# Attention stage: drain semaphore recounted without the decay-row turns, with ordered placeholder increments and adjusted waits on PE and DVE

A Trainium2 kernel in raw Bass, reviewed for correctness before it was run.

## The reference

~~~python
import jax, jax.numpy as jnp
from jax import lax
import numpy as np
D_MODEL = 1024
BATCH = 1
SEQ = 1024
DEPTH = 2
HEAD_DIM = 64
N_HEADS = D_MODEL // HEAD_DIM
N_HEADS_A = N_HEADS // 2
N_HEADS_B = N_HEADS - N_HEADS_A
N_HEADS_C = N_HEADS
IDX_HEADS = 16
IDX_DIM = 64
TOPK_MAX = 256
DIL_PATTERNS = ((128, 1), (512, 4), (2048, 16))
Q_BLOCK = 128
D_FF = 2816
CONV_WIDTH = 3
P_DIM = 256
ROPE_THETA = 10000.0
EPS = 1e-6
N_EVEN = (DEPTH + 1) // 2
N_ODD = DEPTH // 2
EVEN_SPLITS = (N_HEADS_A * HEAD_DIM,) * 3 + (N_HEADS_A,) + (N_HEADS_B * HEAD_DIM,) * 3 + (IDX_HEADS * IDX_DIM, IDX_DIM, IDX_HEADS)
WIN_EVEN = int(sum(EVEN_SPLITS))
WIN_ODD = 3 * N_HEADS_C * HEAD_DIM
kernel_name = "fox_dsa_dilated_hybrid_trunk"
def rmsnorm(x, g):
    xf = x.astype(jnp.float32)
    y = xf * lax.rsqrt(jnp.mean(xf * xf, axis=-1, keepdims=True) + EPS)
    return (y * g.astype(jnp.float32)).astype(x.dtype)
def rope(x, pos):
    half = x.shape[-1] // 2
    inv_freq = ROPE_THETA ** (-jnp.arange(half, dtype=jnp.float32) / half)
    ang = pos.astype(jnp.float32)[:, None] * inv_freq[None, :]
    cos = jnp.cos(ang)[None, :, None, :]
    sin = jnp.sin(ang)[None, :, None, :]
    xf = x.astype(jnp.float32)
    x1, x2 = xf[..., :half], xf[..., half:]
    return jnp.concatenate([x1 * cos - x2 * sin, x2 * cos + x1 * sin], axis=-1).astype(x.dtype)
def fox_attention(q, k, v, log_f):
    B, S, H, D = q.shape
    scale = D ** -0.5
    c = jnp.cumsum(log_f, axis=1).transpose(0, 2, 1)
    kpos = jnp.arange(S)
    def block(i):
        t0 = i * Q_BLOCK
        qb = lax.dynamic_slice_in_dim(q, t0, Q_BLOCK, axis=1)
        cb = lax.dynamic_slice_in_dim(c, t0, Q_BLOCK, axis=2)
        s = jnp.einsum('bqhd,bkhd->bhqk', qb, k, preferred_element_type=jnp.float32) * scale
        s = s + cb[..., :, None] - c[..., None, :]
        qpos = t0 + jnp.arange(Q_BLOCK)
        causal = kpos[None, :] <= qpos[:, None]
        prob = jax.nn.softmax(jnp.where(causal[None, None], s, -jnp.inf), axis=-1)
        return jnp.einsum('bhqk,bkhd->bqhd', prob.astype(v.dtype), v)
    out = lax.map(block, jnp.arange(S // Q_BLOCK))
    return out.transpose(1, 0, 2, 3, 4).reshape(B, S, H, D)
def dsa_attention(q, k, v, q_idx, k_idx, w_idx, topk):
    B, S, H, D = q.shape
    scale = D ** -0.5
    kpos = jnp.arange(S)
    gather = jax.vmap(lambda arr, idx: arr[idx])
    def block(i):
        t0 = i * Q_BLOCK
        qpos = t0 + jnp.arange(Q_BLOCK)
        qi = lax.dynamic_slice_in_dim(q_idx, t0, Q_BLOCK, axis=1)
        wi = lax.dynamic_slice_in_dim(w_idx, t0, Q_BLOCK, axis=1).astype(jnp.float32)
        qb = lax.dynamic_slice_in_dim(q, t0, Q_BLOCK, axis=1)
        logits = jnp.einsum('bqhd,bkd->bqhk', qi, k_idx, preferred_element_type=jnp.float32)
        score = jnp.einsum('bqh,bqhk->bqk', wi, jax.nn.relu(logits))
        visible = kpos[None, :] <= qpos[:, None]
        score = jnp.where(visible[None], score, -jnp.inf)
        _, sel = lax.top_k(score, topk)
        valid = sel <= qpos[None, :, None]
        ks = gather(k, sel)
        vs = gather(v, sel)
        s = jnp.einsum('bqhd,bqkhd->bhqk', qb, ks, preferred_element_type=jnp.float32) * scale
        s = jnp.where(valid[:, None], s, -jnp.inf)
        prob = jax.nn.softmax(s, axis=-1)
        return jnp.einsum('bhqk,bqkhd->bqhd', prob.astype(v.dtype), vs)
    out = lax.map(block, jnp.arange(S // Q_BLOCK))
    return out.transpose(1, 0, 2, 3, 4).reshape(B, S, H, D)
def dilated_window(q, k, v, window, dil):
    B, S, H, D = q.shape
    span = window // dil
    unit = dil * Q_BLOCK
    s_pad = -(-S // unit) * unit
    n_chunk = s_pad // unit
    scale = D ** -0.5
    def to_sub(x):
        x = jnp.pad(x, ((0, 0), (0, s_pad - S), (0, 0), (0, 0)))
        x = x.reshape(B, s_pad // dil, dil, H, D).transpose(0, 2, 1, 3, 4)
        return x.reshape(B, dil, n_chunk, Q_BLOCK, H, D)
    def with_prev(x):
        prev = jnp.pad(x, ((0, 0), (0, 0), (1, 0), (0, 0), (0, 0), (0, 0)))[:, :, :-1]
        return jnp.concatenate([prev, x], axis=3)
    qs = to_sub(q)
    kk = with_prev(to_sub(k))
    vv = with_prev(to_sub(v))
    s = jnp.einsum('brcqhd,brckhd->brchqk', qs, kk, preferred_element_type=jnp.float32) * scale
    qi = jnp.arange(Q_BLOCK)[:, None]
    kj = jnp.arange(2 * Q_BLOCK)[None, :]
    dist = qi + Q_BLOCK - kj
    band = (dist >= 0) & (dist <= span)
    before_start = (jnp.arange(n_chunk) == 0)[:, None, None] & (kj < Q_BLOCK)[None]
    mask = band[None] & ~before_start
    s = jnp.where(mask[None, None, :, None], s, -jnp.inf)
    m = jnp.max(s, axis=-1, keepdims=True)
    e = jnp.exp(s - m)
    den = jnp.sum(e, axis=-1)
    o = jnp.einsum('brchqk,brckhd->brcqhd', e, vv.astype(jnp.float32)) / den.transpose(0, 1, 2, 4, 3)[..., None]
    lse = (m[..., 0] + jnp.log(den)).transpose(0, 1, 2, 4, 3)
    o = o.reshape(B, dil, s_pad // dil, H, D).transpose(0, 2, 1, 3, 4).reshape(B, s_pad, H, D)[:, :S]
    lse = lse.reshape(B, dil, s_pad // dil, H).transpose(0, 2, 1, 3).reshape(B, s_pad, H)[:, :S]
    return o, lse
def dilated_attention(q, k, v):
    outs, lses = [], []
    for window, dil in DIL_PATTERNS:
        o, lse = dilated_window(q, k, v, window, dil)
        outs.append(o)
        lses.append(lse)
    alpha = jax.nn.softmax(jnp.stack(lses, axis=0), axis=0)
    return jnp.einsum('pbsh,pbshd->bshd', alpha, jnp.stack(outs, axis=0)).astype(q.dtype)
def even_mixer(h, w_in, b_f, qn_a, kn_a, qn_b, kn_b, w_out):
    B, S, _ = h.shape
    pos = jnp.arange(S)
    topk = min(TOPK_MAX, S // 4)
    proj = h @ w_in
    cuts = [int(c) for c in np.cumsum(EVEN_SPLITS)[:-1]]
    qa, ka, va, fa, qb, kb, vb, qi, ki, wi = jnp.split(proj, cuts, axis=-1)
    heads = lambda t, n: t.reshape(B, S, n, HEAD_DIM)
    qa = rmsnorm(heads(qa, N_HEADS_A), qn_a)
    ka = rmsnorm(heads(ka, N_HEADS_A), kn_a)
    log_f = jax.nn.log_sigmoid(fa.astype(jnp.float32) + b_f.astype(jnp.float32))
    out_a = fox_attention(qa, ka, heads(va, N_HEADS_A), log_f)
    qb = rope(rmsnorm(heads(qb, N_HEADS_B), qn_b), pos)
    kb = rope(rmsnorm(heads(kb, N_HEADS_B), kn_b), pos)
    qi = rope(qi.reshape(B, S, IDX_HEADS, IDX_DIM), pos) * (IDX_DIM ** -0.5)
    ki = rope(ki[:, :, None, :], pos)[:, :, 0, :]
    wi = wi * (IDX_HEADS ** -0.5)
    out_b = dsa_attention(qb, kb, heads(vb, N_HEADS_B), qi, ki, wi, topk)
    merged = jnp.concatenate([out_a.reshape(B, S, -1), out_b.reshape(B, S, -1)], axis=-1)
    return merged @ w_out
def odd_mixer(h, w_in, qn_c, kn_c, w_out):
    B, S, _ = h.shape
    pos = jnp.arange(S)
    q, k, v = jnp.split(h @ w_in, 3, axis=-1)
    q = rope(rmsnorm(q.reshape(B, S, N_HEADS_C, HEAD_DIM), qn_c), pos)
    k = rope(rmsnorm(k.reshape(B, S, N_HEADS_C, HEAD_DIM), kn_c), pos)
    v = v.reshape(B, S, N_HEADS_C, HEAD_DIM)
    return dilated_attention(q, k, v).reshape(B, S, -1) @ w_out
def causal_dwconv(x, w, b):
    c = x.shape[-1]
    y = lax.conv_general_dilated(x, w[:, None, :].astype(x.dtype), window_strides=(1,),
                                 padding=[(CONV_WIDTH - 1, 0)],
                                 dimension_numbers=('NWC', 'WIO', 'NWC'),
                                 feature_group_count=c)
    return y + b
def conv_ffn(h, w_gate, w_up, conv_w, conv_b, w_down):
    g = causal_dwconv(h @ w_gate, conv_w, conv_b)
    return (jax.nn.gelu(g) * (h @ w_up)) @ w_down
def setup_inputs(seed: int = 0) -> dict:
    key = jax.random.key(seed)
    ks = jax.random.split(key, 24)
    f32 = jnp.float32
    nrm = lambda k, shape, sc: jax.random.normal(k, shape, f32) * sc
    gain = lambda k, shape: 1.0 + 0.05 * jax.random.normal(k, shape, f32)
    return {
        "x": nrm(ks[0], (BATCH, SEQ, D_MODEL), 1.0),
        "p": nrm(ks[1], (DEPTH, BATCH, SEQ, P_DIM), 1.0),
        "norm_mix": gain(ks[2], (DEPTH, D_MODEL)),
        "w_in_even": nrm(ks[3], (N_EVEN, D_MODEL, WIN_EVEN), D_MODEL ** -0.5),
        "b_forget": 3.0 + 0.5 * jax.random.normal(ks[4], (N_EVEN, N_HEADS_A), f32),
        "q_norm_a": gain(ks[5], (N_EVEN, HEAD_DIM)),
        "k_norm_a": gain(ks[6], (N_EVEN, HEAD_DIM)),
        "q_norm_b": gain(ks[7], (N_EVEN, HEAD_DIM)),
        "k_norm_b": gain(ks[8], (N_EVEN, HEAD_DIM)),
        "w_in_odd": nrm(ks[9], (N_ODD, D_MODEL, WIN_ODD), D_MODEL ** -0.5),
        "q_norm_c": gain(ks[10], (N_ODD, HEAD_DIM)),
        "k_norm_c": gain(ks[11], (N_ODD, HEAD_DIM)),
        "w_out": nrm(ks[12], (DEPTH, D_MODEL, D_MODEL), 0.5 * D_MODEL ** -0.5),
        "norm_ffn": gain(ks[13], (DEPTH, D_MODEL)),
        "w_gate": nrm(ks[14], (DEPTH, D_MODEL, D_FF), D_MODEL ** -0.5),
        "w_up": nrm(ks[15], (DEPTH, D_MODEL, D_FF), D_MODEL ** -0.5),
        "conv_w": nrm(ks[16], (DEPTH, CONV_WIDTH, D_FF), CONV_WIDTH ** -0.5),
        "conv_b": nrm(ks[17], (DEPTH, D_FF), 0.02),
        "w_down": nrm(ks[18], (DEPTH, D_FF, D_MODEL), 0.5 * D_FF ** -0.5),
        "norm_ple": gain(ks[19], (DEPTH, D_MODEL)),
        "w_ple_gate": nrm(ks[20], (DEPTH, D_MODEL, D_MODEL), D_MODEL ** -0.5),
        "w_ple_proj": nrm(ks[21], (DEPTH, P_DIM, D_MODEL), 0.5 * P_DIM ** -0.5),
    }
def reference(x, p, norm_mix, w_in_even, b_forget, q_norm_a, k_norm_a, q_norm_b, k_norm_b,
              w_in_odd, q_norm_c, k_norm_c, w_out, norm_ffn, w_gate, w_up, conv_w, conv_b,
              w_down, norm_ple, w_ple_gate, w_ple_proj):
    for i in range(DEPTH):
        h = rmsnorm(x, norm_mix[i])
        j = i // 2
        if i % 2 == 0:
            x = x + even_mixer(h, w_in_even[j], b_forget[j], q_norm_a[j], k_norm_a[j],
                               q_norm_b[j], k_norm_b[j], w_out[i])
        else:
            x = x + odd_mixer(h, w_in_odd[j], q_norm_c[j], k_norm_c[j], w_out[i])
        h = rmsnorm(x, norm_ffn[i])
        x = x + conv_ffn(h, w_gate[i], w_up[i], conv_w[i], conv_b[i], w_down[i])
        gate = jax.nn.sigmoid(rmsnorm(x, norm_ple[i]) @ w_ple_gate[i])
        x = x + gate * (p[i] @ w_ple_proj[i])
    return x
_drawn_inputs = setup_inputs
def setup_inputs(seed=0):
    import zlib
    import numpy as np
    out = dict(_drawn_inputs(seed))
    spreads = {}
    factors = {'norm_mix': 4.154,
     'q_norm_a': 8.0,
     'k_norm_a': 8.0,
     'q_norm_b': 8.0,
     'k_norm_b': 8.0,
     'q_norm_c': 8.0,
     'k_norm_c': 8.0,
     'conv_b': 6.852,
     'norm_ple': 8.0}
    for name, (base, spread) in spreads.items():
        noise = np.random.default_rng([zlib.crc32(name.encode()), seed]).standard_normal(out[name].shape)
        drawn = base * np.exp(spread * noise) if base else spread * noise
        out[name] = __import__('jax').numpy.asarray(drawn.astype(out[name].dtype))
    for name, factor in factors.items():
        out[name] = (out[name] * factor).astype(out[name].dtype)
    return out
~~~

## The kernel before

This version failed with a semaphore race:

~~~text
SemaphoreRace: DVE (I-3419) increments semaphore 117:l0foxa_drained from 2 to 3 and is not ordered after PE (I-3891)'s wait for it >= 1, which can be met by DVE (I-3415) (incremented it to 1) and also by this update: on hardware the wait may pass after either.
~~~

Parts that the change does not touch are left out, as marked.

~~~python
from contextlib import ExitStack
import numpy as np
import concourse.bass as bass
from concourse import mybir
ALU = mybir.AluOpType
ACT = mybir.ActivationFunctionType
AX_X = mybir.AxisListType.X
F32 = mybir.dt.float32
F32R = mybir.dt.float32r
BF16 = mybir.dt.bfloat16
I32 = mybir.dt.int32
P = 128
D = 1024
SEQ = 1024
NT = SEQ // P
KD = D // P
HD = 64
FF = 2816
NFB = FF // P
PD = 256
IDXH = 16
TOPK = 256
TSEL = TOPK // P
EPS = 1e-6
NEG = -1e30
DIL = ((128, 1), (512, 4), (2048, 16))
SCALE = HD ** -0.5
QA, KA, QB, KB_, QI = (512 * n for n in range(5))
TAIL = 4096
F_AT, KI_AT, WI_AT = TAIL, TAIL + 8, TAIL + 72
TAILW = 88
EVEN_SRC = [0, 512, 1544, 2056, 3080, 3592, 1024, 2568]
EVEN_VALUES = (6, 7)
ODD_VALUES = (4, 5)
def host_tables():
# ... lines 36 to 46 left out
    fold = np.concatenate([np.tile(np.eye(HD), (2, 1)), np.zeros((P, HD))], 1)
# ... lines 48 to 56 left out
class Stage:
# ... lines 58 to 60 left out
    def __enter__(self):
        self.ctx.__enter__()
        return self
    def __exit__(self, *a):
        return self.ctx.__exit__(*a)
    def sb(self, name, shape, dt=F32):
        return self.ctx.enter_context(self.nc.sbuf_tensor(f"{self.name}_{name}", shape, dt))
    def ps(self, name, shape, dt=F32):
        return self.ctx.enter_context(self.nc.psum_tensor(f"{self.name}_{name}", shape, dt))
    def sem(self, name):
        self.used.append(self.nc.alloc_semaphore(f"{self.name}_{name}"))
        return self.used[-1]
    def block(self):
        return self.ctx.enter_context(self.nc.Block())
def recycle(nc):
    nc.clear_and_free_semaphores(list(Stage.used))
    Stage.used.clear()
    nc.all_engine_barrier()
def transpose_stage(nc, name, src, hi, lo, ident, kb, gain=None):
# ... lines 80 to 83 left out
    with Stage(nc, name) as st:
# ... lines 85 to 91 left out
        gain_in, squares, mean, minus_half, rstd_ready = (st.sem(n) for n in ("gain_in", "squares", "mean", "mhalf", "rstd"))
        xn_ready, turned, hi_done, lo_done = (st.sem(n) for n in ("xn_ready", "turned", "hi_done", "lo_done"))
        block = st.block()
        def bank(t, h):
            return nbank * (t % 2) + h
        if gain is not None:
            @block.sync
# ... lines 99 to 108 left out
        def _(act):
# ... lines 110 to 114 left out
            for t in range(NT):
                for h in range(nbank):
                    act.wait_ge(turned, nbank * t + h + 1)
                    act.activation(hi[:, h * nb:(h + 1) * nb, t * P:(t + 1) * P],
                                   tp[:, bank(t, h), 0:per].rearrange("p (k n) -> p k n", n=P), ACT.Copy).then_inc(hi_done, 1)
        @block.vector
        def _(dve):
            def make(t):
                if t >= 2:
                    dve.wait_ge(turned, nbank * (t - 1))
                if gain is None:
                    dve.tensor_copy(xn[:, t % 2, :], src[:, t, :]).then_inc(xn_ready, 1)
# ... lines 127 to 144 left out
        def _(pe):
            for t in range(NT):
                pe.wait_ge(xn_ready, t + 1)
                for h in range(nbank):
                    if t >= 2:
                        pe.wait_ge(lo_done, nbank * (t - 2) + h + 1)
                    for k in range(nb):
                        col = (h * nb + k) * P
                        mm = pe.transpose(tp[:, bank(t, h), k * P:(k + 1) * P], xn[:, t % 2, col:col + P], ident)
                    mm.then_inc(turned, 1)
def dense_stage(nc, name, hi, lo, pieces, strip_w, chunks=2, store=None, resid=None, stats=None,
                loop=0, tails=0, rstd_strips=(), vstore=None, value_strips=()):
    S = len(pieces)
    kc = KD // chunks
    widths = [strip_w] * (S - 1) + [tails or strip_w]
    NB = 4
    stat_strips = len(rstd_strips)
    with Stage(nc, name) as st:
        raw = st.sb("raw", [P, 2, kc, strip_w])
# ... lines 164 to 184 left out
        def _(sp):
# ... lines 186 to 192 left out
            if store is not None:
                for b in range(2):
                    sp.sem_inc(stored[b], 16)
            for c in range(chunks):
                load(0, c)
            for s in range(S):
# ... lines 199 to 201 left out
                if store is not None:
                    for t in range(NT):
                        u = NT * s + t
                        if s in value_strips:
                            n = value_strips.index(s)
                            sp.wait_ge(rest_done, NT * n + t + 1)
                            sp.dma_start(vstore[t * P:(t + 1) * P, n * 2 * strip_w:(n + 1) * 2 * strip_w],
# ... lines 209 to 217 left out
        for s in range(S):
            for c in range(chunks):
                n = chunks * s + c
                landed[n] = landed.get(n - 2, 0) + 16 * len(pieces[s])
        def arrival(s, c):
            if isinstance(s, int):
                return landed[chunks * s + c]
            return 16 * (s * (chunks // 2) + c // 2 + 1)
        @block.scalar
        def _(act):
# ... lines 228 to 233 left out
            def body(s, b, w, w_next):
                if w_next:
                    split(s + 1, 1 - b, w_next)
                if store is not None:
                    for t in range(NT):
                        act.wait_ge(filled, NT * s + t + 1)
                        if not isinstance(s, int) or NT * s + t >= 2:
                            act.wait_ge(stored[t % 2], (s * (NT // 2) + (t // 2 + 1)) * 16)
                        if isinstance(s, int) and s in value_strips:
                            act.activation(vout[:, t % 2, :, 0, :], acc[:, t % NB, 0:w].rearrange("p (h d) -> p h d", d=HD),
                                           ACT.Copy).then_inc(copied, 1)
                            act.wait_ge(rest_done, NT * value_strips.index(s) + t + 1)
                            act.sem_inc(bank_free, 1)
                            continue
                        if stats is not None:
# ... lines 249 to 251 left out
                        act.wait_ge(copied, NT * s + t + 1)
                        act.sem_inc(bank_free, 1)
            split(0, 0, widths[0])
            strips(act, body)
        @block.vector
        def _(dve):
# ... lines 258 to 262 left out
            def body(s, b, w, w_next):
                if w_next:
                    split(s + 1, 1 - b, w_next)
                for t in range(NT):
                    if resid is not None:
                        dve.wait_ge(filled, NT * s + t + 1)
                        cols = resid[:, t, bass.ds(s * strip_w, w)]
                        dve.tensor_tensor(cols, acc[:, t % NB, 0:w], cols, ALU.add).then_inc(bank_free, 1)
                    if isinstance(s, int) and s in value_strips:
                        dve.wait_ge(copied, NT * s + t + 1)
                        dve.tensor_tensor(vout[:, t % 2, :, 1, :], acc[:, t % NB, 0:w].rearrange("p (h d) -> p h d", d=HD),
                                          vout[:, t % 2, :, 0, :].bitcast(F32), ALU.subtract).then_inc(rest_done, 1)
                    if stats is not None and (not isinstance(s, int) or s < stat_strips):
                        u = NT * s + t
                        dve.wait_ge(copied, u + 1)
# ... lines 278 to 283 left out
            if stats is not None:
                dve.sem_inc(squared, 2)
                dve.sem_inc(summed, 1)
            split(0, 0, widths[0])
            strips(dve, body)
# ... lines 289 to 301 left out
        def _(pe):
            def body(s, b, w, w_next):
                for t in range(NT):
                    pe.wait_ge(bank_free, NT * s + t + 1)
                    for k in range(KD):
                        if t == 0 and k % kc == 0:
                            pe.wait_ge(lo_ready, chunks * s + k // kc + 1)
                        mm = mm3(pe, acc[:, t % NB, 0:w], hi[:, k, t * P:(t + 1) * P], lo[:, k, t * P:(t + 1) * P],
                                 w_hi[:, b, k, 0:w], w_lo[:, b, k, 0:w], k == 0, k == KD - 1)
                    mm.then_inc(filled, 1)
                pe.wait_ge(filled, NT * (s + 1))
                pe.sem_inc(strip_done, 1)
            pe.sem_inc(bank_free, NB)
            pe.sem_inc(strip_done, 1)
            strips(pe, body)
def attention_stage(nc, name, proj, vsplit, q_at, k_at, v_at, nh, rope, q_gain, k_gain, rstd, q_grp, k_grp,
                    masks, decay, merged, m_at, ident, fold, causal, mask_load=None):
    FOX = decay is not None
    ROWS = ((3, 2, 1, 0), (7, 6, 5, 4))
    KEYS = (4, 8)
    AT = [{t: sum(s + 1 for s in rows[:i]) * P for i, t in enumerate(rows)} for rows in ROWS]
    turn0, turn1 = ([("k", 0), ("c", 0)], [("k", 1), ("c", 1)]) if FOX else ([("k", 0)], [("k", 1)])
    ITEMS = ([("p", 0, 0), ("p", 0, 1), ("p", 0, 2), ("q", 0), ("p", 0, 3), ("f", 1)] + turn0
             + [("p", 1, 0), ("p", 1, 1), ("p", 1, 2), ("q", 1), ("p", 1, 3), ("f", 0)] + turn1
             + [("p", 1, 4), ("p", 1, 5), ("p", 1, 6), ("p", 1, 7)])
    FIRST = [it for it in ITEMS if it[0] in "qkc"]
    ROUNDED = [it for it in ITEMS if it[0] != "f"]
    N, N0, R = len(ITEMS), len(FIRST), len(ROUNDED)
    LAST_IN_BANK = [max(n for n in range(N) if n % 3 == b) for b in range(3)]
    LOGITS_AFTER = {("p", 1, 1): (1, 0, 0), ("q", 1): (1, 0, 1), ("f", 0): (1, 0, 2), ("p", 1, 4): (1, 0, 3),
                    ("p", 1, 5): (1, 1, 0), ("p", 1, 7): (1, 1, 1), ("p", 0, 1): (0, 1, 2), ("q", 0): (0, 1, 3)}
    EXPS_AFTER = {("q", 1): (1, 0, 0), ("k", 1): (1, 0, 1), ("p", 1, 4): (1, 0, 2), ("p", 1, 6): (1, 0, 3),
                  ("p", 1, 7): (1, 1, 0), ("p", 0, 1): (0, 1, 1), ("q", 0): (0, 1, 2), ("p", 0, 3): (0, 1, 3)}
    VALUES_AFTER = {("p", 0, 0): (-1, 1, 6), ("p", 0, 1): (-1, 1, 7), ("q", 0): (0, 0, 0), ("p", 0, 3): (0, 0, 1),
                    ("f", 1): (0, 0, 2), ("k", 0): (0, 0, 3), ("p", 1, 2): (0, 1, 0), ("q", 1): (0, 1, 1),
                    ("p", 1, 3): (0, 1, 2), ("k", 1): (0, 1, 3), ("p", 1, 6): (0, 1, 4), ("p", 1, 7): (0, 1, 5)}
    with Stage(nc, name) as st:
        v = st.sb("v", [P, 2, NT, 2 * HD], F32R)
        raw = st.sb("raw", [P, 2, 2, NT, HD])
        xn = st.sb("xn", [P, 2, NT, HD])
        stage = st.sb("stage", [P, 2, 2, NT, 2, HD])
        gains = st.sb("gains", [P, 2, HD])
        q2 = st.sb("q2", [P, 2, SEQ], F32R)
        kh = st.sb("kh", [P, 2, SEQ], F32R)
        kl = st.sb("kl", [P, 2, SEQ], F32R)
        if FOX:
            col = st.sb("col", [P, 2, NT])
            crow = st.sb("crow", [P, 2, SEQ])
            unit = st.sb("unit", [P, P], F32R)
# ... lines 351 to 370 left out
        raw_in = [st.sem(f"raw_in{b}") for b in range(2)]
        turned, rounded, drained = (st.sem(n) for n in ("turned", "rounded", "drained"))
        s_done, max_done, exp_done = (st.sem(n) for n in ("s_done", "max_done", "exp_done"))
        pv_done, copied, rden_ready, seen = (st.sem(n) for n in ("pv_done", "copied", "rden_ready", "seen"))
        block = st.block()
        LOOP = nh // 2 - 1
        def heads(engine, body):
            body(0, 0, True, False)
            with engine.Fori(0, LOOP) as j:
                body(2 * j + 1, 1, False, False)
                body(2 * j + 2, 0, False, False)
            body(nh - 1, 1, False, True)
        def present(item, last):
            return not (last and item[0] in "qkc")
        def key_tile(h, g, k):
            return h * 12 + (4 * g + k)
        def row_tile(h, g, i):
            return h * 8 + (4 * g + i)
        def nth(h, item):
            return h * N + (N0 + ITEMS.index(item) + 1)
        def nth_rounded(h, item):
            return h * R + (N0 + ROUNDED.index(item) + 1)
        @block.sync
        def _(sp):
            for i, g in enumerate((q_gain, k_gain)):
                sp.dma_start(gains[:, i, :], g.partition_broadcast(P)).then_inc(tab_in, 16)
            if not FOX:
                for i in range(2):
                    sp.dma_start(cs[:, i, :, :], rope[i].rearrange("(t p) c -> p t c", p=P)).then_inc(tab_in, 16)
            def load(h, b):
                for i, at in enumerate((q_at, k_at)):
                    sp.dma_start(raw[:, b, i, :, :],
                                 proj[:, bass.ds(h * HD + at, HD)].rearrange("(t p) c -> p t c", p=P)).then_inc(raw_in[b], 16)
            def load_v(h, b):
                sp.dma_start(v[:, b, :, :].bitcast(F32),
                             vsplit[:, bass.ds(h * (2 * HD) + v_at, 2 * HD)].rearrange("(t p) c -> p t c", p=P)).then_inc(v_in[b], 16)
            for b in range(2):
                load(b, b)
                load_v(b, b)
            if mask_load is not None:
                sp.dma_start(*mask_load).then_inc(mask_in, 16)
            with sp.Fori(0, LOOP) as j:
                for b in range(2):
                    sp.wait_ge(raw_free, 2 * j + b + 1)
# ... lines 415 to 420 left out
        def _(pool):
            half = HD // 2
            pool.wait_ge(tab_in, 32 if FOX else 64)
            base = 0
            if not FOX:
                bc = lambda i, a, b: gains[:, i:i + 1, a:b].to_broadcast([P, NT, b - a])
                for i in range(2):
# ... lines 428 to 431 left out
                pool.wait_ge(pool_step, base)
            per_head = 5 if FOX else 6
            def body(h, b, j):
                at = h * per_head + base
# ... lines 436 to 439 left out
                pool.wait_ge(pool_step, at + 2)
                pool.sem_inc(raw_free, 1)
                if j is not None:
                    pool.wait_ge(turned, j * (2 * N) + (N0 + b * N))
                if FOX:
                    for i in range(2):
                        pool.tensor_tensor(stage[:, b, i, :, :, :], xn[:, i, :, :].unsqueeze(2).to_broadcast([P, NT, 2, HD]),
# ... lines 447 to 449 left out
                else:
# ... lines 451 to 457 left out
                    pool.wait_ge(pool_step, at + 6)
                pool.sem_inc(stage_ready, 1)
            for b in range(2):
                body(b, b, None)
# ... lines 462 to 465 left out
        def _(act):
            def round_turn(item, b, bank):
                kind, half = item
                cols = slice(half * 512, half * 512 + 512)
                dst = {"q": q2, "k": kh}[kind] if kind != "c" else crow
                act.activation(dst[:, b, cols], ring[:, bank, :], ACT.Copy).then_inc(rounded, 1)
            def round_p(item, bank):
                _, g, k = item
                c = max(k - 4 * g, 0) * P
                slot = (4 * g + k) % 4
                act.activation(pt_hi[:, slot, c:512], ring[:, bank, c:512], ACT.Copy).then_inc(rounded, 1)
            def exps(h, b, g, i):
                t = ROWS[g][i]
# ... lines 479 to 482 left out
            def copy_out(h, g):
                act.wait_ge(pv_done, key_tile(h, g, KEYS[g] - 1) + 1)
                act.activation(o_sb[:, g, :], ps_o[:], ACT.Copy).then_inc(copied, 1)
            def body(h, b, first, last):
                for n, item in enumerate(ITEMS):
                    if present(item, last) and item[0] != "f":
                        act.wait_ge(turned, nth(h, item))
                        if item[0] == "p":
                            round_p(item, n % 3)
                        else:
                            round_turn(item, 1 - b, n % 3)
                    if item in EXPS_AFTER:
                        ahead, g, i = EXPS_AFTER[item]
                        if not (ahead and last):
                            exps(h + ahead, 1 - b if ahead else b, g, i)
                    if item == ("p", 0, 2) and not first:
                        copy_out(h - 1, 1)
                    if item == ("p", 1, 0):
                        copy_out(h, 0)
                if last:
                    copy_out(h, 1)
            if FOX:
                act.activation(unit[:], ident, ACT.Copy).then_inc(const_ready, 1)
                act.activation(bar[:], causal, ACT.Copy).then_inc(const_ready, 1)
            for n, item in enumerate(FIRST):
                act.wait_ge(turned, n + 1)
                round_turn(item, 0, n % 3)
            for i in range(4):
                exps(0, 0, 0, i)
            exps(0, 0, 1, 0)
            heads(act, body)
        @block.vector
        def _(dve):
            def rest_turn(item, b, bank):
                kind, half = item
                cols = slice(half * 512, half * 512 + 512)
                if kind == "q":
                    dve.tensor_tensor(q2[HD:P, b, cols], ring[HD:P, bank, :], q2[HD:P, b, cols].bitcast(F32), ALU.subtract).then_inc(drained, 1)
                elif kind == "k":
                    dve.tensor_tensor(kl[:, b, cols], ring[:, bank, :], kh[:, b, cols].bitcast(F32), ALU.subtract).then_inc(drained, 1)
                else:
                    dve.sem_inc(drained, 1)
            def rest_p(item, bank):
                _, g, k = item
                c = max(k - 4 * g, 0) * P
                slot = (4 * g + k) % 4
                dve.tensor_tensor(pt_lo[:, slot, c:512], ring[:, bank, c:512], pt_hi[:, slot, c:512].bitcast(F32),
                                  ALU.subtract).then_inc(drained, 1)
            def normalise(h, b, g, bank):
                dve.reciprocal(rden[:, g, :], den[:, b, g, :]).then_inc(rden_ready, 1)
                dve.wait_ge(rden_ready, h * 2 + (g + 1))
                dve.tensor_tensor(merged[:, 4 * g:4 * g + 4, bass.ds(h * HD + m_at, HD)],
                                  ring[:, bank, 0:4 * HD].rearrange("p (t d) -> p t d", d=HD),
                                  rden[:, g, :].unsqueeze(2).to_broadcast([P, 4, HD]), ALU.mult).then_inc(drained, 1)
            def row_max(h, b, g, i):
                t = ROWS[g][i]
                dve.wait_ge(s_done, row_tile(h, g, i) + 1)
                dve.sem_inc(seen, 1)
                s = ps_s[:, i % 2, 0:(t + 1) * P]
                dve.tensor_tensor_reduce(s, s, crow[:, b, 0:(t + 1) * P] if FOX else masks[t], -SCALE, 1e38, ALU.add, ALU.min,
                                         nmax[:, i:i + 1]).then_inc(max_done, 1)
            def body(h, b, first, last):
                for n, item in enumerate(ITEMS):
                    if item[0] == "f":
                        if item[1] == 1 and first:
                            dve.sem_inc(drained, 1)
                        else:
                            dve.wait_ge(turned, nth(h, item))
                            if item[1] == 1:
                                normalise(h - 1, 1 - b, 1, n % 3)
                            else:
                                normalise(h, b, 0, n % 3)
                    elif present(item, last):
                        dve.wait_ge(rounded, nth_rounded(h, item))
                        if item[0] == "p":
                            rest_p(item, n % 3)
                        else:
                            rest_turn(item, 1 - b, n % 3)
                    elif last:
                        dve.sem_inc(drained, 1)
                    if item in LOGITS_AFTER:
                        ahead, g, i = LOGITS_AFTER[item]
                        if not (ahead and last):
                            row_max(h + ahead, 1 - b if ahead else b, g, i)
                if last:
                    dve.wait_ge(turned, nth(h, ITEMS[-1]) + 1)
                    normalise(h, b, 1, N % 3)
            for n, item in enumerate(FIRST):
                dve.wait_ge(rounded, n + 1)
                rest_turn(item, 0, n % 3)
            if mask_load is not None:
                dve.wait_ge(mask_in, 16)
            for i in range(4):
                row_max(0, 0, 0, i)
            for i in range(2):
                row_max(0, 0, 1, i)
            heads(dve, body)
        @block.tensor
        def _(pe):
            def turn(item, b, bank):
                kind, half = item
                for k in range(4):
                    t = half * 4 + k
                    if kind == "c":
                        src = col[:, b, t:t + 1].to_broadcast([P, P])
                    else:
                        src = stage[:, b, "qk".index(kind), t, :, :].rearrange("p c d -> p (c d)")
                    mm = pe.transpose(ring[:, bank, k * P:(k + 1) * P], src, ident)
                mm.then_inc(turned, 1)
            def p_turn(item, bank):
                _, g, k = item
                for t in range(max(k, 4 * g), 4 * g + 4):
                    c = t % 4 * P
                    mm = pe.transpose(ring[:, bank, c:c + P], p[g][:, AT[g][t] + k * P:AT[g][t] + (k + 1) * P], ident)
                mm.then_inc(turned, 1)
            def fold_out(g, bank):
                for i in range(4):
                    mm = pe.matmul(ring[:, bank, i * HD:(i + 1) * HD], o_sb[:, g, i * P:(i + 1) * P], fold, start=True, stop=True)
                mm.then_inc(turned, 1)
            def logits(h, b, g, i):
                t = ROWS[g][i]
                for at in range(0, (t + 1) * P, 512):
                    end = min(at + 512, (t + 1) * P)
                    s = ps_s[:, i % 2, at:end]
                    q = q2[:, b, t * P:(t + 1) * P]
                    barred = FOX and end == (t + 1) * P
                    pe.matmul(s, q, kl[:, b, at:end], start=True, stop=False)
                    mm = pe.matmul(s, q, kh[:, b, at:end], start=False, stop=not barred)
                    if barred:
                        mm = pe.matmul(ps_s[:, i % 2, t * P:(t + 1) * P], unit[:], bar[:], start=False, stop=True)
                mm.then_inc(s_done, 1)
            def values(h, b, g, k):
                c = max(k - 4 * g, 0) * P
                slot = (4 * g + k) % 4
                pe.matmul(ps_o[:, c:512], v[:, b, k, :], pt_lo[:, slot, c:512], start=(k == 0), stop=False)
                pe.matmul(ps_o[:, c:512], v[:, b, k, :], pt_hi[:, slot, c:512], start=False,
                          stop=(k == KEYS[g] - 1)).then_inc(pv_done, 1)
            def body(h, b, first, last):
                for n, item in enumerate(ITEMS):
                    missing = item == ("f", 1) and first
                    if missing or not present(item, last):
                        pe.sem_inc(turned, 1)
                    else:
                        if n >= 3:
                            pe.wait_ge(drained, nth(h, ITEMS[n - 3]))
                        elif not first:
                            pe.wait_ge(drained, nth(h - 1, ITEMS[LAST_IN_BANK[n]]))
                        if item[0] == "p":
                            if item[2] == 0:
                                pe.wait_ge(exp_done, row_tile(h, item[1], 3) + 1)
                            p_turn(item, n % 3)
                        elif item[0] == "f":
                            of = h - 1 if item[1] == 1 else h
                            pe.wait_ge(copied, of * 2 + (item[1] + 1))
                            fold_out(item[1], n % 3)
                        else:
                            if item == ("q", 0):
                                pe.wait_ge(stage_ready, h + 2)
                            turn(item, 1 - b, n % 3)
                    if item in LOGITS_AFTER:
                        ahead, g, i = LOGITS_AFTER[item]
                        if not (ahead and last):
                            if ahead and i == 0:
                                pe.wait_ge(drained, nth(h, turn0[-1] if g == 0 else turn1[-1]))
                            pe.wait_ge(exp_done, row_tile(h + ahead, g, i) - 1)
                            logits(h + ahead, 1 - b if ahead else b, g, i)
                    if item in VALUES_AFTER:
                        back, g, k = VALUES_AFTER[item]
                        if not (back and first):
                            of, buf = (h - 1, 1 - b) if back else (h, b)
                            if k == 0:
                                if g == 0:
                                    pe.wait_ge(v_in[b], (h - b) * 8 + 16)
                                if not (first and g == 0):
                                    pe.wait_ge(copied, h * 2 + g)
                            pe.wait_ge(drained, nth(of, ("p", g, k)))
                            values(of, buf, g, k)
                if last:
                    for k in (6, 7):
                        pe.wait_ge(drained, nth(h, ("p", 1, k)))
                        values(h, b, 1, k)
                    pe.wait_ge(copied, h * 2 + 2)
                    pe.wait_ge(drained, nth(h, ITEMS[-1]))
                    fold_out(1, N % 3)
            if FOX:
                pe.wait_ge(const_ready, 2)
            pe.wait_ge(stage_ready, 1)
            for n, item in enumerate(FIRST):
                if n >= 3:
                    pe.wait_ge(drained, n - 2)
                turn(item, 0, n % 3)
            pe.wait_ge(drained, N0)
            for i in range(4):
                if i >= 2:
                    pe.wait_ge(exp_done, i - 1)
                logits(0, 0, 0, i)
            for i in range(2):
                pe.wait_ge(exp_done, i + 3)
                logits(0, 0, 1, i)
            heads(pe, body)
def decay_stage(nc, name, proj, b_forget, square, decay, nh):
    with Stage(nc, name) as st:
        f = st.sb("f", [P, NT, nh])
        bias = st.sb("bias", [P, 1, nh])
        a = st.sb("a", [P, NT, nh])
        lf = st.sb("lf", [P, NT, nh])
        ps = st.ps("ps", [P, NT, nh])
        loaded, vstep, astep, sums = (st.sem(n) for n in ("loaded", "vstep", "astep", "sums"))
        block = st.block()
        @block.sync
        def _(sp):
            with nc.allow_non_contiguous_dma(reason="8 columns"):
                sp.dma_start(f[:], proj[:, F_AT:F_AT + nh].rearrange("(t p) c -> p t c", p=P)).then_inc(loaded, 16)
# ... lines 696 to 726 left out
def sel_at(t):
    return sum((s + 1) * P for s in range(TSEL, t))
SELW = sel_at(NT)
NSEL = NT - TSEL
def indexer_stage(nc, name, proj, rope, score, ident):
    T0 = TSEL
    QW = NSEL * P
    with Stage(nc, name) as st:
# ... lines 735 to 748 left out
        raw_in = [st.sem(f"raw_in{b}") for b in range(2)]
        (dup_in, pool_step, raw_free, stage_ready, stage_free, turned, hi_done, lo_done, s_done, relu_done, acc_done, zeroed, s_free) = (
            st.sem(n) for n in ("dup_in", "pool_step", "raw_free", "stage_ready", "stage_free", "turned", "hi_done",
                                "lo_done", "s_done", "relu_done", "acc_done", "zeroed", "s_free"))
        seen = st.sem("seen")
        block = st.block()
        LOOP = IDXH // 2 - 1
        SC = HD ** -0.5 * IDXH ** -0.5
# ... lines 757 to 782 left out
        def _(pool):
# ... lines 784 to 793 left out
            rotate(stage[:, 1, :, :], ki[:], 0, NT, lambda k: pool.wait_ge(pool_step, k))
            pool.sem_inc(stage_ready, 1)
            with pool.Fori(0, IDXH // 2) as j:
                for b in range(2):
# ... lines 798 to 800 left out
                    rotate(stage[:, b, 0:NSEL, :], raw[:, b, :, :], T0, NSEL,
                           lambda k: pool.wait_ge(pool_step, h * 4 + (4 + k)))
                    pool.sem_inc(raw_free, 1)
                    pool.sem_inc(stage_ready, 1)
        halves = [(0, 4), (4, NSEL)]
        @block.scalar
        def _(act):
            def hi_part(h, b, n):
                lo_t, hi_t = halves[n]
                act.wait_ge(turned, h * 2 + (3 + n))
                act.activation(q2[0:HD, b, lo_t * P:hi_t * P], ps_t[0:HD, n, 0:(hi_t - lo_t) * P], ACT.Copy).then_inc(hi_done, 1)
            def body(h, b, more):
                for t in range(T0, NT):
# ... lines 814 to 816 left out
                    act.activation(r[:, t % 2, 0:(t + 1) * P], ps_s[:, t % 2, 0:(t + 1) * P], ACT.Relu).then_inc(relu_done, 1)
                    if t - T0 < 2 and more:
                        hi_part(h + 1, 1 - b, t - T0)
            for n in range(2):
                act.wait_ge(turned, n + 1)
                act.activation(kh[0:HD, n * 512:(n + 1) * 512], ps_t[0:HD, n, :], ACT.Copy).then_inc(hi_done, 1)
            for n in range(2):
# ... lines 824 to 826 left out
        def _(dve):
# ... lines 828 to 832 left out
            def body(h, b, more):
                for t in range(T0, NT):
                    u = h * NSEL + (t - T0)
                    cols = score[:, sel_at(t):sel_at(t + 1)]
                    dve.wait_ge(relu_done, u + 1)
                    dve.sem_inc(s_free, 1)
                    dve.scalar_tensor_tensor(cols, r[:, t % 2, 0:(t + 1) * P], wi[:, t, bass.ds(h, 1)], cols,
                                             ALU.mult, ALU.add).then_inc(acc_done, 1)
                    if t - T0 < 2 and more:
                        lo_part(h + 1, 1 - b, t - T0)
            dve.sem_inc(acc_done, 2)
            dve.wait_ge(tab_in, 64)
            for n in range(2):
# ... lines 846 to 854 left out
        def _(pe):
            def turn(h, b, n):
# ... lines 857 to 859 left out
                pe.wait_ge(lo_done, h * 2 + (1 + n))
                pe.sem_inc(seen, 1)
                for k in range(lo_t, hi_t):
                    mm = pe.transpose(ps_t[0:HD, n, (k - lo_t) * P:(k - lo_t + 1) * P], stage[:, b, k, :], ident)
                mm.then_inc(turned, 1)
                if n == 1:
                    pe.wait_ge(turned, h * 2 + 4)
                    pe.sem_inc(stage_free, 1)
            def body(h, b, more):
                pe.wait_ge(lo_done, h * 2 + 4)
                for t in range(T0, NT):
# ... lines 871 to 877 left out
                    mm.then_inc(s_done, 1)
                    if t - T0 < 2 and more:
                        turn(h + 1, 1 - b, t - T0)
            pe.sem_inc(s_free, 2)
            pe.wait_ge(stage_ready, 1)
            for n in range(2):
                for k in range(4):
                    mm = pe.transpose(ps_t[0:HD, n, k * P:(k + 1) * P], stage[:, 1, n * 4 + k, :], ident)
                mm.then_inc(turned, 1)
            pe.wait_ge(turned, 2)
            pe.sem_inc(stage_free, 2)
            for n in range(2):
                turn(0, 0, n)
# ... lines 891 to 968 left out
def ffn_stage(nc, name, hi, lo, w_gate, w_up, w_down, conv_w, conv_b, x, ident):
    NG = NFB // 2
    with Stage(nc, name) as st:
# ... lines 972 to 1012 left out
        def _(act):
# ... lines 1014 to 1021 left out
            def unit(grp, b, half):
# ... lines 1023 to 1036 left out
                act.activation(a_hi[:, b, cols], act_f[:, half, :], ACT.Copy).then_inc(hi_done, 1)
            def body(grp, last):
                for b in range(2):
                    for half in range(2):
# ... lines 1041 to 1055 left out
        def _(dve):
# ... lines 1057 to 1060 left out
            def unit(grp, b, half):
# ... lines 1062 to 1074 left out
                dve.tensor_tensor(a_lo[:, b, cols], act_f[:, half, :], a_hi[:, b, cols].bitcast(F32), ALU.subtract).then_inc(lo_done, 1)
            def body(grp, last):
                for b in range(2):
                    for half in range(2):
# ... lines 1079 to 1138 left out
def ple_stage(nc, name, hi, lo, p_hi, p_lo, w_gate, w_proj, x):
    KP = PD // P
    KA_ = KD + KP
    CH = KA_ // 2
# ... lines 1143 to 1207 left out
def load_stage(nc, name, pairs):
    with Stage(nc, name) as st:
# ... lines 1210 to 1212 left out
        def _(sp):
            for dst, src in pairs:
                sp.dma_start(dst, src).then_inc(moved, 16)
            sp.wait_ge(moved, 16 * len(pairs))
def trunk(nc, a, out, until=None):
    tiles = lambda ap: ap.rearrange("(t p) c -> p t c", p=P)
    proj = nc.dram_tensor("proj", (SEQ, TAIL + TAILW), F32, kind="Internal").ap()
    vsplit = nc.dram_tensor("vsplit", (SEQ, 2 * D), F32, kind="Internal").ap()
    Stage.used.clear()
    with Stage(nc, "k") as top:
# ... lines 1223 to 1227 left out
        for layer in range(2):
            L = f"l{layer}"
# ... lines 1230 to 1313 left out
NAMES = ["x", "p", "norm_mix", "w_in_even", "b_forget", "q_norm_a", "k_norm_a", "q_norm_b", "k_norm_b",
         "w_in_odd", "q_norm_c", "k_norm_c", "w_out", "norm_ffn", "w_gate", "w_up", "conv_w", "conv_b",
         "w_down", "norm_ple", "w_ple_gate", "w_ple_proj"]
def kernel(**inputs):
# ... lines 1318 to 1322 left out
    aps = {n[3:]: nc.dram_tensor(n, v.shape, mybir.dt.from_np(v.dtype), kind="ExternalInput").ap() for n, v in arrays.items()}
    out = nc.dram_tensor("out", (1, SEQ, D), F32, kind="ExternalOutput").ap()
# ... lines 1325 to 1328 left out
~~~

## The change

The change removes the semaphore race on `drained`, where a bare sequencer increment for a decay-row ("c") turn could overtake the DVE instructions before it. The "c" turns leave the drain count, which gets its own numbering (`DRAINED`, `nth_drained`, `M`, `M0`). Consumers of a "c" bank or of `crow` wait on ACT's `rounded` instead. The placeholder increments that remain, for the missing fold of the first head and the absent turns of the last head, now wait for the engine's own previous count first.

~~~diff
--- before.py
+++ after.py
@@ -325,9 +325,10 @@
              + [("p", 1, 0), ("p", 1, 1), ("p", 1, 2), ("q", 1), ("p", 1, 3), ("f", 0)] + turn1
              + [("p", 1, 4), ("p", 1, 5), ("p", 1, 6), ("p", 1, 7)])
     FIRST = [it for it in ITEMS if it[0] in "qkc"]
     ROUNDED = [it for it in ITEMS if it[0] != "f"]
-    N, N0, R = len(ITEMS), len(FIRST), len(ROUNDED)
+    DRAINED = [it for it in ITEMS if it[0] != "c"]
+    N, N0, R, M, M0 = len(ITEMS), len(FIRST), len(ROUNDED), len(DRAINED), 4
     LAST_IN_BANK = [max(n for n in range(N) if n % 3 == b) for b in range(3)]
     LOGITS_AFTER = {("p", 1, 1): (1, 0, 0), ("q", 1): (1, 0, 1), ("f", 0): (1, 0, 2), ("p", 1, 4): (1, 0, 3),
                     ("p", 1, 5): (1, 1, 0), ("p", 1, 7): (1, 1, 1), ("p", 0, 1): (0, 1, 2), ("q", 0): (0, 1, 3)}
     EXPS_AFTER = {("q", 1): (1, 0, 0), ("k", 1): (1, 0, 1), ("p", 1, 4): (1, 0, 2), ("p", 1, 6): (1, 0, 3),
@@ -389,8 +390,10 @@
         def nth(h, item):
             return h * N + (N0 + ITEMS.index(item) + 1)
         def nth_rounded(h, item):
             return h * R + (N0 + ROUNDED.index(item) + 1)
+        def nth_drained(h, item):
+            return h * M + (M0 + DRAINED.index(item) + 1)
         @block.sync
         def _(sp):
             for i, g in enumerate((q_gain, k_gain)):
                 sp.dma_start(gains[:, i, :], g.partition_broadcast(P)).then_inc(tab_in, 16)
@@ -517,12 +520,10 @@
                 kind, half = item
                 cols = slice(half * 512, half * 512 + 512)
                 if kind == "q":
                     dve.tensor_tensor(q2[HD:P, b, cols], ring[HD:P, bank, :], q2[HD:P, b, cols].bitcast(F32), ALU.subtract).then_inc(drained, 1)
-                elif kind == "k":
+                else:
                     dve.tensor_tensor(kl[:, b, cols], ring[:, bank, :], kh[:, b, cols].bitcast(F32), ALU.subtract).then_inc(drained, 1)
-                else:
-                    dve.sem_inc(drained, 1)
             def rest_p(item, bank):
                 _, g, k = item
                 c = max(k - 4 * g, 0) * P
                 slot = (4 * g + k) % 4
@@ -544,33 +545,40 @@
             def body(h, b, first, last):
                 for n, item in enumerate(ITEMS):
                     if item[0] == "f":
                         if item[1] == 1 and first:
+                            dve.wait_ge(drained, nth_drained(h, item) - 1)
                             dve.sem_inc(drained, 1)
                         else:
                             dve.wait_ge(turned, nth(h, item))
                             if item[1] == 1:
                                 normalise(h - 1, 1 - b, 1, n % 3)
                             else:
                                 normalise(h, b, 0, n % 3)
-                    elif present(item, last):
+                    elif item[0] == "c":
+                        pass
+                    elif not present(item, last):
+                        dve.wait_ge(drained, nth_drained(h, item) - 1)
+                        dve.sem_inc(drained, 1)
+                    else:
                         dve.wait_ge(rounded, nth_rounded(h, item))
                         if item[0] == "p":
                             rest_p(item, n % 3)
                         else:
                             rest_turn(item, 1 - b, n % 3)
-                    elif last:
-                        dve.sem_inc(drained, 1)
                     if item in LOGITS_AFTER:
                         ahead, g, i = LOGITS_AFTER[item]
                         if not (ahead and last):
+                            if FOX and i == 0:
+                                dve.wait_ge(rounded, nth_rounded(h, turn0[-1] if g == 0 else turn1[-1]))
                             row_max(h + ahead, 1 - b if ahead else b, g, i)
                 if last:
                     dve.wait_ge(turned, nth(h, ITEMS[-1]) + 1)
                     normalise(h, b, 1, N % 3)
             for n, item in enumerate(FIRST):
                 dve.wait_ge(rounded, n + 1)
-                rest_turn(item, 0, n % 3)
+                if item[0] != "c":
+                    rest_turn(item, 0, n % 3)
             if mask_load is not None:
                 dve.wait_ge(mask_in, 16)
             for i in range(4):
                 row_max(0, 0, 0, i)
@@ -620,14 +628,17 @@
             def body(h, b, first, last):
                 for n, item in enumerate(ITEMS):
                     missing = item == ("f", 1) and first
                     if missing or not present(item, last):
+                        pe.wait_ge(turned, nth(h, item) - 1)
                         pe.sem_inc(turned, 1)
                     else:
-                        if n >= 3:
-                            pe.wait_ge(drained, nth(h, ITEMS[n - 3]))
+                        if n >= 3 and ITEMS[n - 3][0] == "c":
+                            pe.wait_ge(rounded, nth_rounded(h, ITEMS[n - 3]))
+                        elif n >= 3:
+                            pe.wait_ge(drained, nth_drained(h, ITEMS[n - 3]))
                         elif not first:
-                            pe.wait_ge(drained, nth(h - 1, ITEMS[LAST_IN_BANK[n]]))
+                            pe.wait_ge(drained, nth_drained(h - 1, ITEMS[LAST_IN_BANK[n]]))
                         if item[0] == "p":
                             if item[2] == 0:
                                 pe.wait_ge(exp_done, row_tile(h, item[1], 3) + 1)
                             p_turn(item, n % 3)
@@ -642,9 +653,9 @@
                     if item in LOGITS_AFTER:
                         ahead, g, i = LOGITS_AFTER[item]
                         if not (ahead and last):
                             if ahead and i == 0:
-                                pe.wait_ge(drained, nth(h, turn0[-1] if g == 0 else turn1[-1]))
+                                pe.wait_ge(drained, nth_drained(h, ("k", g)))
                             pe.wait_ge(exp_done, row_tile(h + ahead, g, i) - 1)
                             logits(h + ahead, 1 - b if ahead else b, g, i)
                     if item in VALUES_AFTER:
                         back, g, k = VALUES_AFTER[item]
@@ -654,25 +665,27 @@
                                 if g == 0:
                                     pe.wait_ge(v_in[b], (h - b) * 8 + 16)
                                 if not (first and g == 0):
                                     pe.wait_ge(copied, h * 2 + g)
-                            pe.wait_ge(drained, nth(of, ("p", g, k)))
+                            pe.wait_ge(drained, nth_drained(of, ("p", g, k)))
                             values(of, buf, g, k)
                 if last:
                     for k in (6, 7):
-                        pe.wait_ge(drained, nth(h, ("p", 1, k)))
+                        pe.wait_ge(drained, nth_drained(h, ("p", 1, k)))
                         values(h, b, 1, k)
                     pe.wait_ge(copied, h * 2 + 2)
-                    pe.wait_ge(drained, nth(h, ITEMS[-1]))
                     fold_out(1, N % 3)
             if FOX:
                 pe.wait_ge(const_ready, 2)
             pe.wait_ge(stage_ready, 1)
             for n, item in enumerate(FIRST):
-                if n >= 3:
-                    pe.wait_ge(drained, n - 2)
+                if n >= 3 and FIRST[n - 3][0] == "c":
+                    pe.wait_ge(rounded, n - 2)
+                elif n >= 3:
+                    pe.wait_ge(drained, sum(it[0] != "c" for it in FIRST[:n - 2]))
                 turn(item, 0, n % 3)
-            pe.wait_ge(drained, N0)
+            pe.wait_ge(drained, M0)
+            pe.wait_ge(rounded, N0)
             for i in range(4):
                 if i >= 2:
                     pe.wait_ge(exp_done, i - 1)
                 logits(0, 0, 0, i)
~~~

## The check

The check is the build for the chip, then a run in the instruction-level simulator with its race detector on. The run must end, and the outputs must be finite and agree with the reference within bounds. The ways it can end:

A. it passes
B. a data race: two accesses to the same memory (SBUF, PSUM or DRAM) that nothing orders, a PSUM bank conflict among them
C. a semaphore race: a wait that different increments can meet, or an increment or clear that is not ordered with a wait and can change what the wait sees
D. deadlock or hang: instructions wait on each other for ever, whether the build finds the cycle, the simulator stops, or the run times out
E. NaN or inf turns up in an output or on the way
F. wrong values: finite, but they differ from the reference by more than the check allows
G. a read of memory that was never written or still holds another tile's data, or an access out of bounds
H. the build refuses the kernel: no space, an operand or instruction that the hardware rules do not allow, or a check of the builder such as low-precision accumulation
I. the chip stops the program with an error

## The review, before the run

**Counts for FOX.** `ITEMS` has N=20 entries: p00 p01 p02 q0 p03 f1 k0 c0 p10 p11 p12 q1 p13 f0 k1 c1 p14 p15 p16 p17. N0=6, R=18, M=18, M0=4.

**`drained`.**
- The prologue gives 4 increments (q0, k0, q1, k1), and the items of each head give 18.
- The first head's missing f1 waits for 9 (4 plus p00, p01, p02, q0, p03), then increments to 10. The reported race is closed.
- All remaining increments are DVE completions in order, or a `sem_inc` behind a wait on the previous value.

**`turned`.** The missing f1 waits for 11 (6 + 5), then goes to 12. Safe.

**Ring banks.**
- Item n waits for item n-3. If that is a "c", only ACT read the bank, and `nth_rounded` covers it.
- Across heads, `LAST_IN_BANK` is 18, 19, 17, all "p" items.
- Prologue n=5 waits `rounded` >= 3, and the body starts after `drained` >= 4 and `rounded` >= 6. Safe.
- The dropped wait before the final `fold_out` is covered by the wait on ("p", 1, 7).

**`crow`.** DVE's wait on c0 or c1 before `row_max` is already implied by the later p11 and p15 rounds. The next write of that half follows a PE turn that waits on a later drain. Safe.

**`ps_s`, `nmax`, `p`, `den`.** `exp_done >= row-1` protects the two logit buffers. The exps that overwrite `p` follow the last turn of the old tile. Safe.

**`pt_hi`/`pt_lo` slots.** The slot is k%4, and each `values` call is issued before the turn that reuses its slot (p10 after the values at q0, p03 after the values at p01). Safe.

**`ps_o`, `copied`, `v_in`.** The values 2h, 2h+1 and 16j+16 agree with their producers.

**`rounded` in the last head.** This place deserves the least trust. DVE waits `dve.wait_ge(rounded, nth_rounded(h, item))`, where `nth_rounded` is `h * R + (N0 + ROUNDED.index(item) + 1)`. `ROUNDED` still includes q, k and c. ACT increments `rounded` only under `if present(item, last) and item[0] != "f":`. It has no placeholder for absent turns, unlike PE for `turned` and DVE for `drained`.

Let base = N0 + (nh-1)*R, which heads 0 to nh-2 deliver exactly. In the last head:
- ACT rounds p00, p01, p02, giving base+3. It skips q0, then rounds p03, giving base+4.
- DVE at p03 needs index 4 + 1, so base+5.
- The only way to base+5 is ACT's round of p10, which needs PE's turn of p10.
- Before that turn, PE runs the values attached to ("k", 0), which are (0, 0, 3). They wait `pe.wait_ge(drained, nth_drained(of, ("p", g, k)))` for p03.
- p03's drain is exactly what DVE has not issued.

The cycle is DVE waiting on ACT, ACT on PE, and PE on DVE. No other code shown increments `rounded`. Over the whole head ACT supplies 12 increments, while p17 demands 18. The new PE wait for c0's bank, `pe.wait_ge(rounded, nth_rounded(h, ITEMS[n - 3]))`, would fall short as well. The non-FOX form has the same shortage (12 against 16).

The earlier version carried this too, but its race stopped it in the prologue. No race shows up in the heads before the last, so the stall should be the first failure. The hidden DMA and Pool lines are the residual doubt.

**Numerics and shapes.** The rounded/rest split arithmetic is unchanged, and the new index arithmetic is static or affine in the loop register. No build problem is visible.

Chances: A 3%, B 3%, C 7%, D 82%, E 1%, F 1%, G 1%, H 1%, I 1%.

Forecast: D.

## The result

The version deadlocked.

~~~text
DeadlockException: Deadlock detected!
simulate(): machine quiescent with 22 timeline(s) still parked — deadlock:
  core 0 I-3393: parked on SemWait { wait: SyncWait { sync_type: semaphore, id: 115, ant_name: Some("l0foxa_turned"), wait_mode: sem_ge_imm, wait_value: Some(155), wait_reg: None }, receive_overhead_ns: 8 }
  core 0 I-3395: parked on DeviceAcquire { device: Engine { engine: Activation, component: WAIT_STAGE }, role: OTHER, parts: DeviceParts { mask: 65535, mode: 0 } }
  core 0 I-3397: parked on DeviceAcquire { device: Engine { engine: Activation, component: WAIT_STAGE }, role: OTHER, parts: DeviceParts { mask: 65535, mode: 0 } }
  core 0 I-3399: parked on DeviceAcquire { device: Engine { engine: Activation, component: WAIT_STAGE }, role: OTHER, parts: DeviceParts { mask: 65535, mode: 0 } }
  core 0 I-3401: parked on DeviceAcquire { device: Engine { engine: Activation, component: WAIT_STAGE }, role: OTHER, parts: DeviceParts { mask: 65535, mode: 0 } }
  core 0 I-3403: parked on DeviceAcquire { device: Engine { engine: Activation, component: WAIT_STAGE }, role: OTHER, parts: DeviceParts { mask: 65535, mode: 0 } }
  core 0 I-3405: parked on DeviceAcquire { device: Engine { engine: Activation, component: WAIT_STAGE }, role: OTHER, parts: DeviceParts { mask: 65535, mode: 0 } }
  core 0 I-3407: parked on DeviceAcquire { device: Engine { engine: Activation, component: WAIT_STAGE }, role: OTHER, parts: DeviceParts { mask: 65535, mode: 0 } }
  core 0 I-3409: parked on DeviceAcquire { device: Engine { engine: Activation, component: WAIT_STAGE }, role: OTHER, parts: DeviceParts { mask: 65535, mode: 0 } }
  core 0 I-3834: parked on SemWait { wait: SyncWait { sync_type: semaphore, id: 116, ant_name: Some("l0foxa_rounded"), wait_mode: sem_ge_imm, wait_value: Some(137), wait_reg: None }, receive_overhead_ns: 7 }
  core 0 I-3836: parked on DeviceAcquire { device: Engine { engine: DVE, component: WAIT_STAGE }, role: OTHER, parts: DeviceParts { mask: 65535, mode: 0 } }
  core 0 I-3838: parked on DeviceAcquire { device: Engine { engine: DVE, component: WAIT_STAGE }, role: OTHER, parts: DeviceParts { mask: 65535, mode: 0 } }
  core 0 I-3840: parked on DeviceAcquire { device: Engine { engine: DVE, component: WAIT_STAGE }, role: OTHER, parts: DeviceParts { mask: 65535, mode: 0 } }
  core 0 I-4648: parked on DeviceAcquire { device: Engine { engine: PE, component: WAIT_STAGE }, role: OTHER, parts: DeviceParts { mask: 65535, mode: 0 } }
[cut]
~~~

## The repair

A later version passed the same check. Against the failing version:

~~~diff
--- before.py
+++ after.py
@@ -482,19 +482,22 @@
                 w = (t + 1) * P
                 act.wait_ge(max_done, row_tile(h, g, i) + 1)
                 act.activation(p[g][:, AT[g][t]:AT[g][t] + w], ps_s[:, i % 2, 0:w], ACT.Exp, bias=nmax[:, i:i + 1], scale=-1.0,
                                accum_out=den[:, b, g, t % 4:t % 4 + 1]).then_inc(exp_done, 1)
             def copy_out(h, g):
                 act.wait_ge(pv_done, key_tile(h, g, KEYS[g] - 1) + 1)
                 act.activation(o_sb[:, g, :], ps_o[:], ACT.Copy).then_inc(copied, 1)
             def body(h, b, first, last):
                 for n, item in enumerate(ITEMS):
-                    if present(item, last) and item[0] != "f":
+                    if not present(item, last):
+                        act.wait_ge(rounded, nth_rounded(h, item) - 1)
+                        act.sem_inc(rounded, 1)
+                    elif item[0] != "f":
                         act.wait_ge(turned, nth(h, item))
                         if item[0] == "p":
                             round_p(item, n % 3)
                         else:
                             round_turn(item, 1 - b, n % 3)
                     if item in EXPS_AFTER:
                         ahead, g, i = EXPS_AFTER[item]
                         if not (ahead and last):
                             exps(h + ahead, 1 - b if ahead else b, g, i)
~~~

## Why

**The fault.** In the last head ACT makes too few increments of `rounded`. The target is `h * R + (N0 + ROUNDED.index(item) + 1)`. `ROUNDED` drops only the "f" items, so the q, k and c turns count in every head. ACT increments `rounded` only under `if present(item, last) and item[0] != "f":`, and `present` is false for q, k and c in the last head. PE and DVE stand in for absent turns with `sem_inc`; ACT had nothing. That ACT code and DVE's `dve.wait_ge(rounded, nth_rounded(h, item))` are untouched by the change.

**The numbers.** The stage is `l0foxa`. The reference gives it 8 heads, so the last is h = 7, with N = 20, R = 18, N0 = 6.

- `rounded` enters that head at 6 + 7·18 = 132. ACT rounds p00, p01, p02 (135), skips q0 and rounds p03 (136).
- DVE's target for p03 is 132 + 5 = 137. That is the printed DVE wait.
- ACT then skips k0 and c0 and stands at p10. Its target is `nth` = 7·20 + 6 + 9 = 155. That is the printed ACT wait.

**The cycle, in code order.**

- ACT: the round of p03 and the exponential that follows it are behind. Next comes the wait for p10's turn, and only after it the increment to 137.
- DVE: the q0 placeholder has brought `drained` to 134, and the row maximum attached to q0 follows it. Next comes the wait for 137, and only after it p03's drain, the increment to 135.
- PE: the turns p00 to p03, the fold at f1 and the q0 and k0 placeholders bring `turned` to 153. Next comes the values call attached to ("k", 0), which is (0, 0, 3) and waits for p03's drain, `drained` >= 135. The c0 placeholder (154) and p10's turn (155) stand after it.

So DVE waits for ACT, ACT for PE, and PE for DVE. The `DeviceAcquire … WAIT_STAGE` lines are instructions held up on the same engines. PE's own semaphore wait is not in the lines printed, so its part comes from the code.

**The repair.** Two lines remove the fault: `act.wait_ge(rounded, nth_rounded(h, item) - 1)` and `act.sem_inc(rounded, 1)` for every item not present. At q0 ACT waits for 135 and increments to 136, so p03's round gives 137 and DVE goes on. All 18 increments of the head are now made. PE's wait on `rounded` for the bank of the absent c0 (target 139) and the one for c1 (146) can be met as well. The change to `elif item[0] != "f":` only rearranges the branch.

This is a cure: the counts now match the targets. The `wait_ge` in front keeps the bare increment from passing an unfinished ACTIVATE. A bare `sem_inc` without such a wait was what the earlier version's race report named on `drained`. That an unwaited `sem_inc` on ACT would be reported too is not run.

**What had nothing to do with it.** The renumbering of `drained`, the ordered placeholders on DVE and PE, and the extra `row_max` wait do not cause the stall. The run reached the last head with them, and the repair leaves them alone.

**Not settled.** The earlier version has the same shortage on ACT and DVE, but it was stopped by its race; that it would also have stalled is not run. Without decay the last head has 12 increments against 16, so those stages should stall in the same way; the failing run stopped in `l0foxa` and does not show it.

## On a chip

The chip would hang as well: the three waits depend only on counts, not on timing, and none of them can ever be met. This rests on the code and on the Trainium skill's "Debugging Trainium Hangs", which names an unsatisfiable set of semaphore waits as a cause of kernel hangs.

## The review in hindsight

The review forecast D and named this cycle. The deciding step was to compare the list that numbers the waits with the condition that guards the increments: "`ROUNDED` still includes q, k and c", against ACT's `if present(item, last) and item[0] != "f":`. It then counted ACT to base+4 and DVE's target to base+5 in the last head. With base 132 that is the printed 137, and it placed ACT at p10, the printed 155. It found this in code that the change leaves as it was.

There is one loose step. "The first head's missing f1 waits for 9 … The reported race is closed" ties the report to the wrong place. The report has `drained` going from 2 to 3, which in the prologue is the bare increment for ("c", 0) after q0 and k0. What closes it is the removal of that increment. The review's own later words, "its race stopped it in the prologue", fit that reading. The forecast did not depend on it.

## What to carry to other kernels

When a wait's target is computed from a list of items, check that the engine that increments makes one increment for every entry of that list in every head, the first and the last included. If a trip skips items, give each semaphore numbered by that list, for example, a numbering that leaves those items out, as the change did with c for `drained`, or its own placeholder on the engine that owns the count, ordered behind that engine's previous increment. A placeholder on the other engines' semaphores does not help. After the repair of one semaphore, recount the others in the same protocol, because an early failure can hide a shortage that only a later trip reaches.
